# A change to a kernel

A Trainium2 kernel in raw Bass. Each change is traced through the code before it is run; then its result is given, and at the end why.

## The inputs

From the reference program:

~~~python
D_MODEL = 1024
BATCH = 1
SEQ = 512
DEPTH = 1
DEC_BATCH = 8
DEC_SEQ = 1
PAST_LEN = 2048
PAGE_SIZE = 128
MLA_HEADS = 16
Q_LORA = 384
KV_LORA = 256
NOPE_DIM = 64
ROPE_DIM = 32
V_DIM = 64
ROPE_THETA = 10000.0
Q_BLOCK = 128
SM_SCALE = 1.0 / math.sqrt(NOPE_DIM + ROPE_DIM)
SSM_EXPAND = 2
D_INNER = SSM_EXPAND * D_MODEL
SSM_HEAD_DIM = 64
SSM_HEADS = D_INNER // SSM_HEAD_DIM
SSM_GROUPS = 8
HEADS_PER_GROUP = SSM_HEADS // SSM_GROUPS
D_STATE = 128
CONV_W = 4
CONV_DIM = D_INNER + 2 * SSM_GROUPS * D_STATE
SSD_CHUNK = 128
D_FF = 4 * D_MODEL
EPS = 1e-6
IN_SPLITS = (Q_LORA, KV_LORA, ROPE_DIM, D_INNER, CONV_DIM, SSM_HEADS, D_MODEL, D_MODEL)
D_IN_PROJ = sum(IN_SPLITS)
kernel_name = "hybrid_mla_ssd_gated_decode_step"
~~~

The reference program's inputs, by name, type and shape:

~~~text
x_prompt: float32 [1, 512, 1024]
x_sample: float32 [8, 1, 1024]
cache_kv_latent: float32 [1, 160, 128, 256]
cache_k_rope: float32 [1, 160, 128, 32]
state_ssm: float32 [1, 8, 32, 64, 128]
state_conv: float32 [1, 8, 3, 4096]
page_table: int32 [8, 16]
w_in: float32 [1, 1024, 8896]
g_pre_mix: float32 [1, 1024]
g_q: float32 [1, 384]
w_uq: float32 [1, 384, 16, 96]
g_kv: float32 [1, 256]
w_uk: float32 [1, 256, 16, 64]
w_uv: float32 [1, 256, 16, 64]
w_conv: float32 [1, 4, 4096]
b_conv: float32 [1, 4096]
dt_bias: float32 [1, 32]
a_log: float32 [1, 32]
d_skip: float32 [1, 32]
g_ssm: float32 [1, 2048]
w_br_attn: float32 [1, 1024, 1024]
w_br_ssm: float32 [1, 2048, 1024]
w_out: float32 [1, 1024, 1024]
g_post_mix: float32 [1, 1024]
g_pre_mlp: float32 [1, 1024]
w_up: float32 [1, 1024, 4096]
w_down: float32 [1, 4096, 1024]
g_post_mlp: float32 [1, 1024]
~~~

## The kernel

This version passes the check below. Parts that the changes do not touch are left out, as marked.

~~~python
import numpy as np
import concourse.bass as bass
from concourse import mybir
from contextlib import ExitStack
F32 = mybir.dt.float32
F32R = mybir.dt.float32r
I32 = mybir.dt.int32
ALU = mybir.AluOpType
ACT = mybir.ActivationFunctionType
AX = mybir.AxisListType
P = 128
D_MODEL, SEQ, NB = 1024, 512, 8
T = SEQ + NB
HALF = T // 2
PAST, PAGE = 2048, 128
HEADS, Q_LORA, KV_LORA, NOPE, ROPE, V_DIM = 16, 384, 256, 64, 32, 64
D_INNER, SSM_HEADS, GROUPS, STATE, CONV_W = 2048, 32, 8, 128, 4
HPG = SSM_HEADS // GROUPS
CONV_DIM = D_INNER + 2 * GROUPS * STATE
D_FF = 4096
EPS = 1e-6
SM_SCALE = 1.0 / float(np.sqrt(NOPE + ROPE))
NEG = -1e30
CHUNK = 128
NCH = SEQ // CHUNK
KT = D_MODEL // P
# ... lines 27 to 32 stand in the diff
IN_LIN = ["x0", "x1", "b", "c", "z0", "z1"]
HEAD_LIN = ["uq0", "uq1", "uk", "uv", "ql", "bB"]
TAIL_LIN = ["bc"] + [f"s{m}" for m in range(8)]
FIRST_LIN = IN_LIN
STEADY_LIN = HEAD_LIN + ["x0", "sA0", "x1", "bC", "sA1", "b", "sA2", "c", "sA3", "z0", "z1"] + TAIL_LIN
LAST_LIN = HEAD_LIN + ["sA0", "bC", "sA1", "sA2", "sA3"] + TAIL_LIN
FIRST_CH = IN_LIN
STEADY_CH = ["UQ", "UKV"] + IN_LIN + ["SA", "SB"]
LAST_CH = ["UQ", "UKV", "SA", "SB"]
PRE_LIN = ["bcx", "misc", "q0", "q1", "q2", "kv0", "kv1", "bcq", "bckv"]
# ... lines 43 to 46 left out
LIN_OV = LIN_D + NB * len(ROW_LIN)
# ... lines 48 to 52 left out
CH_C = len(PRE_CH)
CH_D = CH_C + len(FIRST_CH) + 7 * len(STEADY_CH) + len(LAST_CH)
CH_OV = CH_D + 2 * NB
# ... lines 56 to 58 left out
N_CHUNKS = CH_G + 8 * 8
# ... lines 60 to 63 left out
        self.index, self.slot, self.turn = index, slot, turn
# ... lines 65 to 68 left out
def looped(base, per, i, k):
    return Place(i * per + (base + k), (base + k) % 2, i * (per // 2) + (base + k) // 2)
def c_place(base, first, steady, last, i, name):
    if isinstance(i, int) and i == 0:
        return fixed(base + first.index(name))
    start = base + len(first)
    if isinstance(i, int) and i == GROUPS:
        return fixed(start + 7 * len(steady) + last.index(name))
# ... lines 77 to 81 left out
class Chain:
    def __init__(self, eng, sem):
        self.eng, self.sem, self.base, self.local, self.i, self.per = eng, sem, 0, 0, 0, 0
    def link(self, ins):
        self.local += 1
        ins.then_inc(self.sem, 1)
        self.eng.wait_ge(self.sem, self.i * self.per + (self.base + self.local))
    def enter(self, i, per):
        self.base += self.local
        self.local, self.i, self.per = 0, i, per
    def leave(self, trips):
        assert self.local == self.per, f"links per iteration: {self.local}, stated {self.per}"
        self.base += trips * self.per
        self.local, self.i, self.per = 0, 0, 0
SMALL = {}
ARENA = 16708
SEMAPHORES = """w_loaded0 w_loaded1 w_split w_used w_hi_done dve_chain act_chain lin_done lin_free
    x_in0 x_in1 x_in2 x_in3 consts_in ones_set pe_gate sp_gate act_gate exp_alog sq_x stat_done rstd_diag norm_val norm_hi act_ready
# ... lines 100 to 104 left out
    oa_hi oa_ready pg_k0 pg_k1 pg_r qb_ready sc_done s_bias s_exp  ga_tanh gb_tanh
    bias_row top_row m_row m_col s_own s_mix p_tr p_row o_lat o_row o_sum o_done olat_hi_s olat_ready ov_hi ov_ready mg_val mg_hi mg_ready
    x_sum mix_sum x2_sum acc_sum mix_sq x_again n_stat n_diag x2_val x2_sq h_val h_hi h_ready relu_a f_hi f_ready acc_sq y_val y_out""".split()
def _lay_small():
    at = 0
# ... lines 110 to 114 left out
N_SMALL = _lay_small()
def build_layer(nc, d, o):
    ctx = ExitStack()
    with ctx:
        def sb(name, shape, dt=F32):
            return ctx.enter_context(nc.sbuf_tensor(name, shape, dt))
        def sem(name):
            return ctx.enter_context(nc.semaphore(name))
# ... lines 123 to 130 left out
        o_attn = sb("o_attn", [P, KT, SEQ])
# ... lines 132 to 135 left out
        small = sb("small", [P, N_SMALL])
        ident = sb("ident", [P, P])
        amask = sb("amask", [P, P])
        smask = sb("smask", [P, P])
        ropet = sb("ropet", [P, T])
        ones = sb("ones", [P, P])
        rows = sb("rows", [P, 2, NCH, SSM_HEADS])
        cs3 = sb("cs3", [SSM_HEADS, SEQ + 16])
        csm = sb("csm", [SSM_HEADS, HPG, CHUNK])
        sdm = sb("sdm", [SSM_HEADS, HPG, 16])
        sdec = sb("sdec", [P, 2, 16])
        dtx = sb("dtx", [P, 2, NB])
        ysum = sb("ysum", [P, NB])
        qlat = sb("qlat", [P, 2, NB, HEADS])
        qpe_s = sb("qpe_s", [P, NB, HEADS])
        kpe_s = sb("kpe_s", [P, NB])
        ckv_s = sb("ckv_s", [P, 2, NB])
        qlb = sb("qlb", [P, 2, 32])
        qpb = sb("qpb", [P, 32])
        olat = sb("olat", [P, 2, NB, HEADS])
        pages = sb("pages", [1, NB * PAGES], I32)
        st = sb("st", [P, 3, 8])
        diag_flat = sb("diag", [P, T])
        diag = diag_flat[:, :].rearrange("p (c t) -> p c t", c=8)
        snb = sb("snb", [P, 3])
        sm = sb("sm", [P, 8])
        sms = sb("sms", [P, 8])
        ahead = sb("ahead", [SSM_HEADS, 1])
        arena = sb("arena", [P, ARENA])
        at = [0]
        def part(n, pat=None, **kw):
            v = arena[:, at[0]:at[0] + n]
            at[0] += n
            assert at[0] <= ARENA, at[0]
            return v.rearrange(pat, **kw) if pat else v
# ... lines 171 to 174 left out
        at[0] = 0
        raw = part(4 * RAWW, "p (k t) -> p k t", k=4)
# ... lines 177 to 180 left out
        sC = cacc_flat[:, 0:NB * STATE].rearrange("p (b n) -> p b n", b=NB)
        sz = part(2 * T, "p (k t) -> p k t", k=2)
        yT = part(2 * T, "p (k t) -> p k t", k=2)
        state = part(256)
        sT = arena[:, at[0]:at[0] + 1024].rearrange("p (b n) -> p b n", b=NB)
# ... lines 186 to 188 left out
        rtmp = arena[:, at[0]:at[0] + T]
        Mt = part(512, "p (h l) -> p h l", h=HPG)
        Cx = part(512, "p (h l) -> p h l", h=HPG)
        xdt = part(256)
        xdte = part(256)
        Brow = part(128)
        V = part(512, "p (c v) -> p c v", c=NCH)
        Pq = part(1024, "p (u s) -> p u s", u=2)
        PT = part(512)
# ... lines 198 to 207 stand in the diff
        own_head = part(HEADS)
        mix_w = part(HEADS)
        sum_w = part(HEADS)
        rl = part(HEADS)
        pnb = part(HEADS)
        srow = part(256)
        at[0] = ARENA - KT * T
        sga = part(KT * T, "p (k t) -> p k t", k=KT)
        tg = diag_flat
        at[0] = 0
# ... lines 218 to 223 left out
        lin = ctx.enter_context(nc.psum_tensor("lin", [P, 2, 2, 512], F32))
        Pb = ctx.enter_context(nc.psum_tensor("Pb", [P, 4, 512], F32))
        def small_of(name, k=0):
            a, _ = SMALL[name]
            return small[:, bass.ds(k + a, 1)] if not isinstance(k, int) else small[:, a + k:a + k + 1]
        def lin_cols(pl, lo=0, hi=P):
            return lin[lo:hi, pl.slot, :, 0:HALF]
        def cols(ap2d):
            return ap2d.rearrange("p (a b) -> p a b", a=2)
        def at_g(ap3, g):
            if isinstance(g, int):
                return ap3[:, g, :]
            return ap3[:, bass.ds(g, 1), :].rearrange("p a b -> p (a b)")
# ... lines 237 to 242 left out
        S = {n: sem(n) for n in SEMAPHORES}
        block = ctx.enter_context(nc.Block())
        @block.sync
        def _(sp):
            def load_chunk(n, slot):
                sp.dma_start(w_stage[:, slot, :],
                             d["wall"][bass.ds(n, 1), :, :].rearrange("a p c -> p (a c)") if not isinstance(n, int)
                             else d["wall"][n, :, :]).then_inc(S[f"w_loaded{slot}"], 16)
            def next_chunk(n, slot):
                sp.wait_ge(S["w_split"], n - 1)
                load_chunk(n, slot)
            def stream(first, last):
                pairs = (last - first) // 2
                for i in range(0, pairs):
                    for j in range(2):
                        next_chunk(i * 2 + (first + j), (first + j) % 2)
                if (last - first) % 2:
                    next_chunk(last - 1, (last - 1) % 2)
            for k in range(4):
                sp.dma_start(x_sb[:, 2 * k:2 * k + 2, :], d["xT"][:, 2 * k:2 * k + 2, :]).then_inc(S[f"x_in{k}"], 16)
            for dst, name in ((small, "small"), (ident, "ident"), (ropet, "ropet"), (amask, "amask"),
                              (smask, "smask"), (pages, "pages")):
# ... lines 265 to 305 stand in the diff
                sp.dma_start(x2[:, 2 * k:2 * k + 2, :], d["xT"][:, 2 * k:2 * k + 2, :]).then_inc(S["x_again"], 16)
            stream(CH_F, N_CHUNKS)
            for k in range(KT):
                sp.wait_ge(S["y_val"], k + 1)
                sp.dma_start(o["yT"][:, k, :], mix[:, k, :]).then_inc(S["y_out"], 16)
            sp.wait_ge(S["y_out"], 16 * KT)
        @block.gpsimd
        def _(pool):
            def split(first, last):
                for i in range(0, (last - first) // 2):
                    for j in range(2):
                        slot = (first + j) % 2
                        pool.wait_ge(S["w_hi_done"], i * 2 + (first + j + 1))
# ... lines 319 to 331 left out
        def _(pe):
# ... lines 333 to 338 left out
            def linear(pl, ch, offs, rhs, opens=True, between=None, rhs_ready=None, at_turn=None):
# ... lines 340 to 343 left out
                def passes(k, of):
                    off, (rh, rl) = offs[k], rhs[k]
                    for w, r, p in of:
                        r = (rh, rl)[r]
                        for hf in range(2):
                            mm = pe.matmul(lin[:, pl.slot, hf, 0:HALF], w[:, ch.slot, off:off + P],
                                           r[:, hf * HALF:(hf + 1) * HALF],
                                           start=(k == 0 and p == 0), stop=(k == n - 1 and p == 2))
                            if opens and k == 0 and p == 0 and hf == 0:
                                open_chunk(ch, mm)
                    return mm
# ... lines 355 to 364 left out
                for k in range(n):
                    mm = passes(k, ((w_lo, 0, 2),))
                mm.then_inc(S["lin_done"], 1)
# ... lines 368 to 371 left out
            def statistics(out, src, n):
                for c in range(8):
                    for k in range(n):
                        mm = pe.matmul(out[:, c:c + 1], src[:, k, TOKT * c:TOKT * (c + 1)], ones[:, 0:1],
                                       start=(k == 0), stop=(k == n - 1))
                return mm
            def broadcast_stat(pl):
                free_slot(pl)
                for hf in range(2):
                    mm = pe.matmul(lin[:, pl.slot, hf, 0:HALF], ones[0:TOKT, :], diag[0:TOKT, 4 * hf:4 * hf + 4, :],
                                   start=True, stop=True)
                mm.then_inc(S["lin_done"], 1)
# ... lines 384 to 393 left out
            for c in range(NCH):
                pe.transpose(Pb[:, 3, 32 * c:32 * c + 32], cs3[:, CHUNK * c:CHUNK * (c + 1)], ident[0:32, 0:32])
            for c in range(NCH):
                tr = pe.transpose(Pb[:, 3, 128 + 32 * c:160 + 32 * c], dtw[0:32, 0, CHUNK * c:CHUNK * (c + 1)],
                                  ident[0:32, 0:32])
# ... lines 399 to 407 left out
            def group(i):
# ... lines 409 to 418 left out
                def scores(u):
# ... lines 420 to 424 left out
                    pe.matmul(Pb[:, pb, q * P:(q + 1) * P], ident[:, :], amask[:, :],
                              start=False, stop=True).then_inc(S["scores"], 1)
                def transposes(u):
                    q, pb = u % 4, u % 2
                    pe.wait_ge(S["prob_ready"], g * 8 + (u + 1))
                    for j in range(q + 1):
                        tr = pe.transpose(Pb[:, 2, j * P:(j + 1) * P], Pq[:, pb, j * P:(j + 1) * P], ident[:, :])
                    tr.then_inc(S["pt_done"], 1)
                def values(u):
                    h, q, pb = u // 4, u % 4, u % 2
                    pe.wait_ge(S["pt_ready"], g * 8 + (u + 1))
                    for j in range(q + 1):
                        mm = pe.matmul(Pb[64 * h:64 * h + 64, pb, 0:P], V[:, j, 64 * h:64 * h + 64],
                                       PT[:, j * P:(j + 1) * P], start=(j == 0), stop=(j == q))
                    mm.then_inc(S["pv_done"], 1)
                def scan_front(c):
# ... lines 441 to 443 left out
                    tok = slice(CHUNK * c, CHUNK * (c + 1))
                    pe.matmul(lin[:, pl.slot, 0, :], ones[0:32, :], csm[:, :, :], start=True, stop=True)
                    for t in range(3):
                        pe.transpose(lin[:, pl.slot, 1, t * P:(t + 1) * P], xc[:, t, tok], ident[:, :])
                    pe.matmul(lin[:, pl.slot, 1, 3 * P:4 * P], xc[:, 2, tok], xc[:, 3, tok],
                              start=True, stop=True).then_inc(S["lin_done"], 1)
                def scan_back(c):
# ... lines 451 to 453 left out
                    for h in range(HPG):
                        out = Pb[64 * (h % 2):64 * (h % 2) + 64, 3, P * (h // 2):P * (h // 2) + P]
                        pe.matmul(out, xdt[:, 64 * h:64 * h + 64], Mt[:, h, :], start=True, stop=(c == 0))
                        if c:
                            pe.matmul(out, state[:, 64 * h:64 * h + 64], Cx[:, h, :], start=False, stop=True)
# ... lines 459 to 468 left out
                for c in range(NCH):
                    for k in range(2):
                        tok = slice(CHUNK * c, CHUNK * (c + 1))
# ... lines 472 to 474 left out
                        for n, (x, w) in enumerate(((a, wh), (a, wl), (b, wh))):
                            mm = pe.matmul(lin[:, pl.slot, 0, c * P:(c + 1) * P], x, w,
                                           start=(k == 0 and n == 0), stop=(k == 1 and n == 2))
                mm.then_inc(S["lin_done"], 1)
# ... lines 479 to 481 left out
                for k in range(2):
                    out = lin[:, pl.slot, 0, 16 * k:16 * k + 16]
                    for n, (w, r) in enumerate(((w_hi, qbd_hi), (w_hi, qbd_lo), (w_lo, qbd_hi))):
                        mm = pe.matmul(out, w[:, ch.slot, 256 + k * P:384 + k * P], r[:, :],
                                       start=(n == 0), stop=(n == 2))
                mm.then_inc(S["lin_done"], 1)
# ... lines 488 to 491 left out
                def on_all(name, k):
                    pl = c_lin(i, name)
                    free_slot(pl)
                    for b in range(NB):
                        mm = pe.matmul(lin[:, pl.slot, b // 4, (b % 4) * P:(b % 4 + 1) * P],
                                       xc[:, k, SAMP0 + 4 * b:SAMP0 + 4 * b + 1].to_broadcast([P, P]), ident[:, :],
                                       start=True, stop=True)
                    mm.then_inc(S["lin_done"], 1)
# ... lines 500 to 527 left out
                broadcast_stat(c_lin(i, "bc"))
                for m in range(8):
                    linear(c_lin(i, f"s{m}"), c_chunk(i, "SA" if m < 4 else "SB"),
                           [(m % 4) * P, 512 + (m % 4) * P], mid_rhs(5, 2), opens=(m % 4 == 0),
                           rhs_ready=(S["g_ready"], g * 2) if m == 0 else None)
            group(0)
            for i in range(1, GROUPS):
                group(i)
            group(GROUPS)
            pe.drain().then_inc(S["groups_over"], 1)
# ... lines 538 to 562 stand in the diff
                pe.matmul(lin[0:1, row_lin(b, "SN").slot, 1, 0:P], sms[:, 0:1], ident[:, :], start=True, stop=True
                          ).then_inc(S["top_row"], 1)
            def row_spread(b):
                pe.wait_ge(S["m_row"], b + 1)
                pe.matmul(lin[:, row_lin(b, "SN").slot, 1, P:P + 1], srow[0:1, 0:P], ones[0:1, 0:1], start=True, stop=True
                          ).then_inc(S["m_col"], 1)
                pe.wait_ge(S["s_exp"], b + 1)
                for i in range(4):
                    tr = pe.transpose(Pb[:, 2, i * P:(i + 1) * P], Pexp[:, i * P:(i + 1) * P], ident[:, :])
                tr.then_inc(S["p_tr"], 1)
            def row_values(b):
                pe.wait_ge(S["p_row"], b + 1)
                pe.wait_ge(S["pg_r"], (b + 1) * (16 * PAGES))
                if b:
                    pe.wait_ge(S["o_done"], b)
                for i in range(4):
                    for n in range(4):
                        mm = pe.matmul(Pb[32 * n:32 * n + 32, 3, 0:256], PTs[:, i, 32 * n:32 * n + 32],
                                       kr[:, 4 * n + i, :], start=(i == 0), stop=(i == 3))
                mm.then_inc(S["o_lat"], 1)
            def row_merge(b):
# ... lines 584 to 589 left out
                for k in range(2):
                    mm = pe.matmul(Pb[:, 3, 256 + 16 * k:272 + 16 * k], ol_sb[:, k * P:(k + 1) * P], mix_w,
                                   start=True, stop=True)
                mm.then_inc(S["o_sum"], 1)
            for b in range(NB):
# ... lines 595 to 597 left out
                linear(row_lin(b, "ga"), fixed(CH_D + 2 * b), K8, act_rhs(),
                       at_turn={3: lambda: row_tops(b), 7: lambda: row_spread(b)})
                linear(row_lin(b, "gb"), fixed(CH_D + 2 * b + 1), K8, act_rhs(), between=lambda: row_values(b))
            row_merge(NB - 1)
# ... lines 602 to 604 left out
            for pr in range(8):
# ... lines 606 to 608 left out
                for k in range(2):
                    off = (pr % 4) * 256 + k * P
                    view = [x[:, k * P:(k + 1) * P].rearrange("p (b h) -> p b h", b=NB)[:, :, 2 * pr:2 * pr + 2]
                            for x in (olat_hi, olat_lo)]
                    for n, (w, r) in enumerate(((w_hi, view[0]), (w_hi, view[1]), (w_lo, view[0]))):
                        mm = pe.matmul(lin[:, pl.slot, 0, 16 * pr:16 * pr + 16], w[:, ch.slot, off:off + P], r,
                                       start=(k == 0 and n == 0), stop=(k == 1 and n == 2))
                        if pr % 4 == 0 and k == 0 and n == 0:
                            open_chunk(ch, mm)
            mm.then_inc(S["lin_done"], 1)
            pe.wait_ge(S["oa_ready"], KT)
# ... lines 620 to 635 left out
            def up(lin_at, ch_at, first=False):
                for j in range(4):
                    linear(lin_at(j), ch_at(j), K8, act_rhs(), rhs_ready=(S["h_ready"], 0) if first and j == 0 else None)
# ... lines 639 to 643 left out
            up(lambda j: fixed(LIN_G + j), lambda j: fixed(CH_G + j), first=True)
# ... lines 645 to 658 left out
        def _(act):
# ... lines 660 to 700 left out
            def group(i):
# ... lines 702 to 704 left out
                hist = d["hist"]
                def history():
                    if has_rest:
                        act.wait_ge(S["xc_ready"], i * 4)
                        act.wait_ge(S["conv_out"], i * 16)
                        act.dma_start(raw[:, :, SAMP0:RAWW],
                                      hist[bass.ds(i, 1)].rearrange("a p k c -> p (a k) c")).then_inc(S["hist_in"], 16)
                    else:
                        act.dma_start(raw[:, :, SAMP0:RAWW], hist[0]).then_inc(S["hist_in"], 16)
                def raw_evac(k, between=None):
# ... lines 715 to 718 left out
                    if has_in:
                        pl = c_lin(i, IN_LIN[k])
                        done(pl)
                        act.activation(raw[:, k, 3:3 + HALF], lin[:, pl.slot, 0, 0:HALF], ACT.Copy)
                        act.activation(raw[:, k, 3 + HALF:3 + SEQ], lin[:, pl.slot, 1, 0:SEQ - HALF], ACT.Copy
# ... lines 724 to 735 left out
                def finish_inputs():
# ... lines 737 to 741 left out
                    act.dma_start(o["convT"][bass.ds(i, 1)].rearrange("a p k c -> p (a k) c") if has_rest
                                  else o["convT"][0], raw[:, :, SEQ:RAWW]).then_inc(S["conv_out"], 16)
                    for t in range(2):
                        if has_rest:
                            act.wait_ge(S[f"st_out{t}"], i * 16)
                        src = d["state"][:, bass.ds(i * 4 + 2 * t, 2), :, :] if has_rest \
                            else d["state"][:, 2 * t:2 * t + 2, :, :]
# ... lines 749 to 766 left out
                for h in range(2):
# ... lines 768 to 770 left out
                    act.activation(qbd_hi[64 * h:64 * h + 64, 8 * h:8 * h + 8], lin[0:64, pl.slot, 1, HALF - NB:HALF],
# ... lines 772 to 778 left out
                act.activation(V[:, 0:2, :], lin[:, pl.slot, 0, 0:256].rearrange("p (c v) -> p c v", c=2), ACT.Copy
# ... lines 780 to 788 left out
                def output_out(u):
                    h, q, pb = u // 4, u % 4, u % 2
                    act.wait_ge(S["pv_done"], g * 8 + (u + 1))
                    act.activation(at_g(o_attn[64 * h:64 * h + 64], g)[:, q * P:(q + 1) * P],
                                   Pb[64 * h:64 * h + 64, pb, 0:P], ACT.Copy).then_inc(S["o_ready"], 1)
                for c in range(NCH):
# ... lines 795 to 799 left out
                    act.activation(Brow[:, :], lin[:, pl.slot, 1, 256:384], ACT.Copy).then_inc(S["a_row"], 1)
                    exponent(u + 1)
                    act.wait_ge(S["a_seg"], g * 4 + (c + 1))
                    act.activation(ecs[:, :, :], lin[:, pl.slot, 0, :].rearrange("p (h l) -> p h l", h=HPG),
# ... lines 804 to 818 left out
                    if c == 0:
                        for t in range(2):
                            act.wait_ge(S["st_new"], g * 2 + (t + 1))
                            act.dma_start(o["stateT"][:, bass.ds(g * 4 + 2 * t, 2), :, :].rearrange(
# ... lines 823 to 827 left out
                act.dma_start(o["ssmT"][bass.ds(g, 1)].rearrange("a p c -> p (a c)"), state[:, :]
# ... lines 829 to 834 left out
                    act.wait_ge(S["g_val"], g * 2 + (t + 1))
                    act.activation(mid_hi[:, 5 + t, :], yT[:, t, :], ACT.Copy).then_inc(S["g_hi"], 1)
                round_chunk(c_chunk(i, "SB"))
                if has_in:
                    finish_inputs()
                else:
                    round_chunk(c_chunk(i, "SB").next())
            group(0)
            for i in range(1, GROUPS):
# ... lines 844 to 854 stand in the diff
            act.wait_ge(S["groups_over"], 3)
# ... lines 856 to 866 stand in the diff
                act.wait_ge(S["s_bias"], b + 1)
                act.activation(Pexp[:, :], Pb[:, b % 2, :], ACT.Exp, bias=sms[:, 1:2], scale=SM_SCALE,
                               accum_out=sms[:, 3:4]).then_inc(S["s_exp"], 1)
                round_chunk(fixed(CH_D + 2 * b + 1))
                act.wait_ge(S["m_col"], b + 1)
                act.activation(sms[:, 4:5], lin[:, pl_of("SN").slot, 1, P:P + 1], ACT.Exp, bias=sms[:, 2:3],
                               scale=-SM_SCALE).then_inc(S["s_mix"], 1)
                act.wait_ge(S["bias_row"], b + 1)
                act.activation(srow[0:1, 192:224], srow[0:1, 160:192], ACT.Exp, scale=SM_SCALE).then_inc(S["s_own"], 1)
                act.wait_ge(S["p_tr"], b + 1)
                act.activation(PTs[:, :, :], Pb[:, 2, :].rearrange("p (i c) -> p i c", i=4), ACT.Copy
                               ).then_inc(S["p_row"], 1)
                done(pl_of("ga"))
                act.activation(cols(at_g(sga, b)), lin_cols(pl_of("ga")), ACT.Tanh, scale=0.5
                               ).then_inc(S["ga_tanh"], 1)
                round_chunk(fixed(CH_D + 2 * b + 2))
# ... lines 883 to 889 stand in the diff
                row(b, False)
            row(NB - 1, True)
            act.wait_ge(S["o_done"], NB)
            act.activation(olat_hi[:, :], olat[:, :, :, :].rearrange("p k b h -> p (k b h)"), ACT.Copy
                           ).then_inc(S["olat_hi_s"], 1)
            round_chunk(fixed(CH_OV + 1))
            round_chunk(fixed(CH_E))
            done(fixed(LIN_OV))
            for h in range(2):
                src = lin[64 * h:64 * h + 64, LIN_OV % 2, 0, 0:128].rearrange("p (k b h) -> p k b h", k=8, h=2)
# ... lines 900 to 944 left out
        def _(dve):
# ... lines 946 to 949 left out
            def inverse_rms(src, mean_scale, signal):
# ... lines 951 to 954 left out
                for _ in range(3):
# ... lines 956 to 958 left out
                dve.tensor_tensor(diag[0:TOKT], repeat(ident[0:TOKT, 0:TOKT], 8), spread(y, TOKT), ALU.mult
                                  ).then_inc(signal, 1)
            def normed(n, src, gain, pl, val, hi_of, lo_of, s_val, s_hi, s_ready, base):
                done(pl)
                def low(k):
                    dve.wait_ge(s_hi, base + k + 1)
                    dve.tensor_tensor(lo_of(k), val(k), hi_of(k).bitcast(F32), ALU.subtract).then_inc(s_ready, 1)
                for k in range(n):
                    dve.scalar_tensor_tensor(cols(val(k)), cols(src(k)), gain(k), lin_cols(pl), ALU.mult, ALU.mult
                                             ).then_inc(s_val, 1)
                    if k:
                        low(k - 1)
                low(n - 1)
                dve.nop().then_inc(S["lin_free"], 1)
            dve.memset(ones[:, :], 1.0).then_inc(S["ones_set"], 1)
            dve.memset(qbd_hi[:, :].bitcast(F32), 0.0)
            dve.memset(qbd_lo[:, :].bitcast(F32), 0.0)
            dve.memset(qlb[:, :, :], 0.0)
            dve.memset(qpb[:, :], 0.0)
            dve.memset(acc[:, :, :], 0.0)
            dve.wait_ge(S["consts_in"], 16 * 6)
            for name in ("conv", "gssm", "gpost"):
                a, n = SMALL[name]
                link(dve.tensor_scalar(small[:, a:a + n], small[:, a:a + n], 0.5, None, ALU.mult))
            dve.wait_ge(S["exp_alog"], 1)
            link(dve.tensor_scalar(ahead[:, :], ahead[:, :], -1.0, None, ALU.mult))
            for k in range(1, 4):
                dve.wait_ge(S["sq_x"], k + 1)
                add = dve.tensor_tensor(sq[:, 0:2, :], sq[:, 0:2, :], sq[:, 2 * k:2 * k + 2, :], ALU.add)
                if k < 3:
                    link(add)
# ... lines 990 to 995 left out
            def softplus():
# ... lines 997 to 1008 left out
                link(dve.tensor_copy(cs3[:, SEQ:SEQ + NB], x_[:, SEQ:T]))
                for c in range(NCH):
                    last = dve.tensor_tensor_scan(cs3[:, CHUNK * c:CHUNK * (c + 1)], m_[:, 0:CHUNK],
                                                  u_[:, CHUNK * c:CHUNK * (c + 1)], 0.0, ALU.mult, ALU.add)
                last.then_inc(S["cs_ready"], 1)
            done(fixed(1))
            link(dve.tensor_tensor(cols(x_sb[64:96, 7, :]), lin_cols(fixed(1), 96, 128), cols(ropet[96:128, :]), ALU.mult))
            link(dve.tensor_tensor(cols(Kt[64:96, 0, :]), lin_cols(fixed(1), 64, 96), cols(ropet[64:96, :]), ALU.mult))
# ... lines 1017 to 1019 left out
            dve.tensor_copy(kpe_s[64:96, :], Kt[64:96, 0, SEQ:T]).then_inc(S["lin_free"], 1)
# ... lines 1021 to 1032 left out
            inverse_rms(Pb[0:TOKT, 0, 0:8], 1.0 / KV_LORA, S["rstd_diag"])
# ... lines 1034 to 1044 left out
            def group(i):
# ... lines 1046 to 1048 left out
                def raw_samples(k):
                    if has_in:
# ... lines 1051 to 1055 left out
                        dve.tensor_copy(raw[:, k, SAMP0 + 3:RAWW:4], lin[:, pl.slot, 1, HALF - NB:HALF]
# ... lines 1057 to 1092 left out
                onehot = ident[0:32, bass.ds(g * 4, 4)]
# ... lines 1094 to 1108 left out
                def scan_front(c):
                    pl = c_lin(i, f"sA{c}")
                    done(pl)
                    tok = slice(CHUNK * c, CHUNK * (c + 1))
                    heads = bass.ds(g * 4, 4)
                    link(dve.tensor_tensor(seg[:, :, :], lin[:, pl.slot, 0, :].rearrange("p (h l) -> p h l", h=HPG),
                                           spread(rows[:, 0, c, heads], CHUNK), ALU.subtract))
                    dve.tensor_tensor(seg[:, :, :], seg[:, :, :], repeat(smask[:, :], HPG), ALU.min
                                      ).then_inc(S["a_seg"], 1)
                    dve.wait_ge(S["a_row"], g * 4 + (c + 1))
                    link(dve.tensor_tensor(xdt[:, :].rearrange("p (h d) -> p h d", h=HPG),
                                           lin[:, pl.slot, 1, 0:256].rearrange("p (h d) -> p h d", h=HPG),
# ... lines 1121 to 1125 left out
                    dve.tensor_tensor(Mt[:, :, :], repeat(lin[:, pl.slot, 1, 384:512], HPG), seg[:, :, :], ALU.mult
# ... lines 1127 to 1131 left out
                def scan_back(c):
# ... lines 1133 to 1137 left out
                    if c == 0:
                        dve.tensor_copy(state[:, :], Pb[:, 3, 256:512]).then_inc(S["state_ready"], 1)
                        dve.wait_ge(S["state_ready"], g * 4 + 1)
                        return
                    link(dve.tensor_tensor(state[:, :].rearrange("p (h d) -> p h d", h=HPG),
                                           state[:, :].rearrange("p (h d) -> p h d", h=HPG),
# ... lines 1144 to 1148 left out
                    dve.tensor_tensor(state[:, :], state[:, :], Pb[:, 3, 256:512], ALU.add
# ... lines 1150 to 1154 left out
                for h in range(2):
                    pl = c_lin(i, f"uq{h}")
                    done(pl)
                    link(dve.tensor_tensor(cols(rtmp[64:96, :]), lin_cols(pl, 96, 128), cols(ropet[96:128, :]), ALU.mult))
                    link(dve.tensor_tensor(cols(Qt[64:96, h, :]), lin_cols(pl, 64, 96), cols(ropet[64:96, :]), ALU.mult))
                    link(dve.tensor_tensor(Qt[64:96, h, :], Qt[64:96, h, :], rtmp[64:96, :], ALU.add))
                    dve.wait_ge(S["qbd_hi_s"], g * 2 + (h + 1))
                    dve.tensor_tensor(qbd_lo[64 * h:64 * h + 64, 8 * h:8 * h + 8],
                                      lin[0:64, pl.slot, 1, HALF - NB:HALF],
                                      qbd_hi[64 * h:64 * h + 64, 8 * h:8 * h + 8].bitcast(F32), ALU.subtract
                                      ).then_inc(S["lin_free"], 1)
                    dve.tensor_copy(qpe_s[64:96, :, bass.ds(g * 2 + h, 1)].rearrange("p b o -> p (b o)"),
# ... lines 1167 to 1174 left out
                dve.tensor_copy(V[:, 2:4, :], lin[:, pl.slot, 0, 256:512].rearrange("p (c v) -> p c v", c=2)
# ... lines 1176 to 1178 left out
                for k in range(2):
                    cp = dve.tensor_copy(qlat[:, k, :, bass.ds(g * 2, 2)],
                                         lin[:, pl.slot, 0, 16 * k:16 * k + 16].rearrange("p (h b) -> p b h", h=2))
# ... lines 1182 to 1193 left out
                bB = lin[:, pl.slot, :, :].rearrange("p a (b n) -> p (a b) n", b=4)
# ... lines 1195 to 1202 left out
                def sample_y(t):
# ... lines 1204 to 1207 left out
                    bC = lin[:, pl.slot, :, :].rearrange("p a (b n) -> p (a b) n", b=4)
# ... lines 1209 to 1264 left out
                        silu(2 + m // 4)
            group(0)
            for i in range(1, GROUPS):
                group(i)
            group(GROUPS)
            dve.drain().then_inc(S["groups_over"], 1)
            for k in range(KT):
                dve.wait_ge(S["oa_hi"], k + 1)
                dve.tensor_tensor(mid_lo[:, k, 0:SEQ], o_attn[:, k, :], mid_hi[:, k, 0:SEQ].bitcast(F32), ALU.subtract
# ... lines 1274 to 1284 stand in the diff
                link(dve.tensor_tensor(pnb, Pb[:, 3, 304:320], rl, ALU.mult))
                for k in range(2):
                    link(dve.tensor_tensor(olat[:, k, b, :], Pb[:, 3, 256 + 16 * k:272 + 16 * k], rl, ALU.mult))
                    ol = dve.scalar_tensor_tensor(olat[:, k, b, :], pnb, ckv_s[:, k, b:b + 1], olat[:, k, b, :],
                                                  ALU.mult, ALU.add)
                ol.then_inc(S["o_done"], 1)
            def row(b):
                def pl_of(name):
                    return fixed(LIN_D + b * len(ROW_LIN) + ROW_LIN.index(name))
                dve.wait_ge(S["sc_done"], b + 1)
# ... lines 1295 to 1297 left out
                if b < NB - 1:
# ... lines 1299 to 1303 left out
                link(dve.reduce_max(srow[0:1, 128:160], lin[0:1, slot, 1, 0:P].rearrange("p (n h) -> p h n", n=4), AX.X))
                dve.tensor_tensor(srow[0:1, 0:P].rearrange("p (n h) -> p n h", n=4),
                                  repeat(lin[0:1, slot, 0, 0:32], 4), repeat(srow[0:1, 128:160], 4), ALU.max
                                  ).then_inc(S["m_row"], 1)
                dve.wait_ge(S["m_row"], b + 1)
                dve.tensor_tensor(srow[0:1, 160:192], lin[0:1, slot, 0, 0:32], srow[0:1, 0:32], ALU.subtract
# ... lines 1310 to 1317 left out
                dve.wait_ge(S["o_lat"], b + 1)
# ... lines 1319 to 1322 left out
            for n in range(4):
                link(dve.tensor_copy(own_head[32 * n:32 * n + 32, :], ident[32 * n:32 * n + 32, 32 * n:32 * n + HEADS]))
            queries(0)
            for b in range(NB):
                row(b)
            row_out(NB - 1)
# ... lines 1329 to 1331 left out
            for h in range(2):
                dve.wait_ge(S["ov_hi"], h + 1)
                src = lin[64 * h:64 * h + 64, LIN_OV % 2, 0, 0:128].rearrange("p (k b h) -> p k b h", k=8, h=2)
# ... lines 1335 to 1393 left out
            def down(lin_at, last=False):
                for m in range(8):
# ... lines 1396 to 1399 left out
                    if last and m:
                        square_sum(m - 1)
                if last:
# ... lines 1403 to 1409 left out
            la = LIN_G + 76
            up(lambda k: fixed(la + k), 1, 7)
            down(lambda k: fixed(la + 4 + k))
            down(lambda k: fixed(la + 12 + k), last=True)
            dve.wait_ge(S["n_stat"], 3)
            inverse_rms(Pb[0:TOKT, 0, 0:8], 1.0 / D_MODEL, S["n_diag"])
            pl = fixed(LIN_H)
            done(pl)
            for k in range(KT):
# ... lines 1419 to 1425 stand in the diff
    return w.reshape(-1, P, w.shape[1]).transpose(1, 0, 2)
def weight_stream(w_in, w_uq, w_uk, w_uv, w_br_attn, w_br_ssm, w_out, w_up, w_down):
    b = np.cumsum([0, Q_LORA, KV_LORA, ROPE, D_INNER, CONV_DIM, SSM_HEADS, D_MODEL, D_MODEL])
    w = {n: w_in[:, b[k]:b[k + 1]] for k, n in enumerate(["q", "kv", "pe", "z", "xbc", "dt", "ga", "gb"])}
    wall = np.zeros((N_CHUNKS, P, 1024), np.float32)
    n = [0]
    def put(*parts):
        at = 0
        for x in parts:
            x = x.reshape(P, -1)
            wall[n[0], :, at:at + x.shape[1]] = x
# ... lines 1437 to 1441 left out
    put(tiles(np.concatenate([w["dt"], np.zeros((D_MODEL, 32), np.float32), pe, pe[:, 16:32], pe[:, 0:16]], axis=1)))
# ... lines 1443 to 1453 left out
    def group_rest(name, g):
        if name == "UQ":
            u = w_uq[:, 2 * g:2 * g + 2, :]
            u = np.concatenate([u, u[:, :, 80:96], u[:, :, 64:80]], axis=2)
            put(tiles(u.reshape(Q_LORA, 256)))
        elif name == "UKV":
            uk = w_uk[:, 2 * g:2 * g + 2, :].reshape(KV_LORA, P)
            uv = w_uv[:, 2 * g:2 * g + 2, :].reshape(KV_LORA, P)
# ... lines 1462 to 1475 left out
    for half in range(2):
        put(*[tiles(w_uv[:, 2 * pr:2 * pr + 2, :].reshape(KV_LORA, P)) for pr in range(4 * half, 4 * half + 4)])
# ... lines 1478 to 1491 left out
    assert n[0] == N_CHUNKS, n
    return wall
def lay_out(x):
    a = {k: np.asarray(v) for k, v in x.items()}
    w = {k: a[k][0] for k in ("w_in", "w_uq", "w_uk", "w_uv", "w_br_attn", "w_br_ssm", "w_out", "w_up", "w_down")}
    out = {"wall": weight_stream(**w)}
    tok = np.concatenate([a["x_prompt"][0], a["x_sample"][:, 0]], axis=0)
    out["xT"] = tiles(tok.T)
    ch = {"x0": 0, "x1": P}
    conv = np.concatenate([a["w_conv"][0], a["b_conv"][0][None]], axis=0).T
# ... lines 1502 to 1507 left out
    small = np.zeros((P, N_SMALL), np.float32)
    for name, (at, n) in SMALL.items():
        if name in vec:
            small[:, at:at + n] = vec[name].reshape(n, P).T
    small[0:32, SMALL["dtbias"][0]] = a["dt_bias"][0]
    small[0:32, SMALL["alog"][0]] = a["a_log"][0]
    at, n = SMALL["conv"]
    small[:, at:at + n] = conv[chan].transpose(2, 0, 1, 3).reshape(P, n)
    out["small"] = small
    i = np.arange(P)
    out["ident"] = np.eye(P, dtype=np.float32)
    out["amask"] = np.where(i[None, :] <= i[:, None], 0, NEG).astype(np.float32)
    out["smask"] = np.where(i[:, None] <= i[None, :], 0, NEG).astype(np.float32)
    half = ROPE // 2
    inv = (np.float32(10000.0) ** (-np.arange(half, dtype=np.float32) / np.float32(half))).astype(np.float32)
    pos = np.concatenate([np.arange(SEQ), np.full(NB, PAST)]).astype(np.float32)
    ang = (inv[:, None] * pos[None, :]).astype(np.float32)
    rt = np.zeros((P, T), np.float32)
    rt[64:80] = rt[80:96] = np.cos(ang)
    rt[96:112] = -np.sin(ang)
    rt[112:128] = np.sin(ang)
    out["ropet"] = rt
# ... lines 1530 to 1537 stand in the diff
    out["hist"] = hist.reshape(GROUPS, P, 4, 4 * NB)
    out["state"] = a["state_ssm"][0]
    return {k: np.ascontiguousarray(v) for k, v in out.items()}, chan
def give_back(r, chan):
    y = r["yT"].transpose(2, 1, 0).reshape(T, D_MODEL)
    kv = r["kvT"].transpose(2, 1, 0).reshape(T, KV_LORA)
    pe = r["kpeT"].T
    conv = np.zeros((CONV_DIM, RAWW - SEQ), np.float32)
    conv[chan.reshape(-1)] = r["convT"].transpose(0, 2, 1, 3).reshape(-1, RAWW - SEQ)
    rows = conv[:, 3:].reshape(CONV_DIM, NB, 4)[:, :, 1:4]
    ssm = r["ssmT"].reshape(GROUPS, STATE, HPG, 64).transpose(0, 2, 3, 1).reshape(SSM_HEADS, 64, STATE)
# ... lines 1549 to 1552 left out
def build(nc, arrays):
    d = {n: nc.dram_tensor("in_" + n, arrays[n].shape, mybir.dt.from_np(arrays[n].dtype), kind="ExternalInput").ap()
         for n in INS}
    o = {n: nc.dram_tensor("out_" + n, tuple(shape), F32, kind="ExternalOutput").ap() for n, shape in OUTS.items()}
    build_layer(nc, d, o)
def kernel(**inputs):
# ... lines 1559 to 1563 left out
    r = run_bass_kernel_spmd(nc, [{"in_" + n: arrays[n] for n in INS}], core_ids=[0])
    return give_back({n: r.results[0]["out_" + n] for n in OUTS}, chan)
~~~

## The check

Each version is built for the chip and then run in the instruction-level simulator with its race detector on. The run must end, and the outputs must be finite and agree with the reference within bounds. A version can fail by a data race, a semaphore race, a deadlock, NaN or inf, wrong values, a read of memory that it has not written, or a refusal by the build. The simulator fills memory that was never written with NaN and refuses most reads of bytes that still belong to an earlier tile.

## Change 1, to the kernel above

~~~diff
--- before.py
+++ after.py
@@ -27,6 +27,7 @@
 TOKT = 65
 N_PHYS = 160
 PAGES = PAST // PAGE
+KPAGE = KV_LORA + ROPE
 RAWW = 3 + SEQ + 4 * NB
 CONVW = RAWW - 3
 SAMP0 = SEQ + 3
@@ -198,10 +199,8 @@
         sS = part(2048, "p (t b n) -> p t b n", t=2, b=NB)
         Qt = part(2 * T, "p (h t) -> p h t", h=2)
         at[0] = 0
-        kT0 = part(PAGES * 256, "p (j c) -> p j c", j=PAGES)
-        kT1 = o_attn[:, :, :].rearrange("p k t -> p (k t)").rearrange("p (j c) -> p j c", j=PAGES)
-        kr = part(PAGES * 256, "p (j c) -> p j c", j=PAGES)
-        ropek = part(PAGES * PAGE, "p (j t) -> p j t", j=PAGES)
+        kT = [part(PAGES * KPAGE, "p (j c) -> p j c", j=PAGES) for _ in range(2)]
+        kr = o_attn[:, :, :].rearrange("p k t -> p (k t)").rearrange("p (j c) -> p j c", j=PAGES)
         Pexp = part(PAST // 4)
         PTs = part(512, "p (i c) -> p i c", i=4)
         ol_sb = part(256)
@@ -265,41 +264,45 @@
                 sp.dma_start(dst[:, :], d[name]).then_inc(S["consts_in"], 16)
             load_chunk(0, 0)
             load_chunk(1, 1)
-            def load_keys(b, odd, latents=range(PAGES), ropes=range(PAGES)):
-                lo = 64 + 32 * odd
-                for j in sorted(set(latents) | set(ropes)):
-                    page = sp.value_load(pages[0:1, bass.ds(b * PAGES + j, 1)], min_val=0, max_val=N_PHYS - 1)
-                    if j in latents:
-                        sp.dma_start((kT0, kT1)[odd][:, j, :],
-                                     d["cache"][bass.ds(page, 1), :, 0:256].rearrange("a p c -> p (a c)")
-                                     ).then_inc(S[f"pg_k{odd}"], 16)
-                    if j in ropes:
-                        sp.dma_start(ropek[lo:lo + 32, j, :],
-                                     d["rope"][bass.ds(page, 1), :, :].rearrange("a p c -> p (a c)")
-                                     ).then_inc(S[f"pg_k{odd}"], 16)
+            page_regs = [sp.alloc_register(f"sp_page{q}") for q in range(4)]
+            def load_pages(b, first, last, dst, lo, hi, landed):
+                for j in range(first, last):
+                    if j == first or j % 4 == 0:
+                        end = min(last, j // 4 * 4 + 4)
+                        sp.load(page_regs[:end - j], pages[0:1, b * PAGES + j:b * PAGES + end])
+                        base = j
+                    page = sp.snap(page_regs[j - base], min_val=0, max_val=N_PHYS - 1)
+                    sp.dma_start(dst[:, j, :], d["cache"][bass.ds(page, 1), :, lo:hi].rearrange("a p c -> p (a c)")
+                                 ).then_inc(landed, 16)
+            def load_keys(b, first, last):
+                load_pages(b, first, last, kT[b % 2], 0, KPAGE, S[f"pg_k{b % 2}"])
+            def load_rows(b, first, last):
+                load_pages(b, first, last, kr, KPAGE, KPAGE + 256, S["pg_r"])
             stream(2, CH_D - 1)
-            assert PAGES // 2 * 256 <= 4 * RAWW
+            assert 7 * KPAGE <= 4 * RAWW
             sp.wait_ge(S["xc_ready"], 4 * GROUPS)
             sp.wait_ge(S["conv_out"], 16 * GROUPS)
-            load_keys(0, 0, range(PAGES // 2), ())
+            load_keys(0, 0, 7)
             for n in range(CH_D - 1, CH_D + 2):
                 next_chunk(n, n % 2)
             sp.wait_ge(S["groups_over"], 3)
             for n in ("st_out0", "st_out1", "state_out"):
                 sp.wait_ge(S[n], 16 * GROUPS)
             sp.wait_ge(S["kpe_out"], 16)
-            load_keys(0, 0, range(PAGES // 2, PAGES), range(PAGES // 2, PAGES))
+            load_keys(0, 7, 12)
             sp.wait_ge(S["oa_ready"], KT)
-            load_keys(1, 1)
-            for j in range(2):
-                next_chunk(CH_D + 2 + j, (CH_D + j) % 2)
-            for i in range(1, NB // 2):
-                for odd in range(2):
-                    sp.wait_ge(S["sc_done"], i * 2 + (odd - 1))
-                    sp.sem_inc(S["sp_gate"], 1)
-                    load_keys(i * 2 + odd, odd)
-                    for j in range(2):
-                        next_chunk(i * 4 + (CH_D + 2 * odd + j), (CH_D + j) % 2)
+            load_rows(0, 0, 8)
+            load_keys(1, 0, PAGES)
+            for b in range(NB - 1):
+                if b + 2 < NB:
+                    sp.wait_ge(S["sc_done"], b + 1)
+                    load_keys(b + 2, 0, 8)
+                next_chunk(CH_D + 2 * b + 2, CH_D % 2)
+                if b + 2 < NB:
+                    load_keys(b + 2, 8, PAGES)
+                next_chunk(CH_D + 2 * b + 3, (CH_D + 1) % 2)
+                sp.wait_ge(S["o_lat"], b + 1)
+                load_rows(b + 1, 0, 8)
             stream(CH_OV, CH_F)
             sp.wait_ge(S["lin_free"], LIN_OV)
             for k in range(4):
@@ -538,25 +541,27 @@
             def row_lin(b, name):
                 return fixed(LIN_D + b * len(ROW_LIN) + ROW_LIN.index(name))
             def row_scores(b):
-                odd, bank = b % 2, b % 2
-                lo = 64 + 32 * odd
+                bank = b % 2
                 pe.wait_ge(S["qb_ready"], b + 1)
                 pl = row_lin(b, "SN")
                 free_slot(pl)
                 for k in range(2):
                     pe.matmul(lin[0:1, pl.slot, 0, 0:32], snb[:, k:k + 1], qlb[:, k, :], start=(k == 0), stop=False)
-                pe.matmul(lin[0:1, pl.slot, 0, 0:32], snb[lo:lo + 32, 2:3], qpb[lo:lo + 32, :], start=False, stop=True
+                pe.matmul(lin[0:1, pl.slot, 0, 0:32], snb[64:96, 2:3], qpb[64:96, :], start=False, stop=True
                           ).then_inc(S["lin_done"], 1)
-                pe.wait_ge(S[f"pg_k{odd}"], (b // 2 + 1) * (32 * PAGES))
+                pe.wait_ge(S[f"pg_k{b % 2}"], (b // 2 + 1) * (16 * PAGES))
                 if b >= 2:
                     pe.wait_ge(S["s_exp"], b - 1)
                 for k in range(2):
                     for n in range(4):
                         pe.matmul(Pb[32 * n:32 * n + 32, bank, :], qlb[:, k, :],
-                                  (kT0, kT1)[odd][:, 4 * n:4 * n + 4, k * P:(k + 1) * P], start=(k == 0), stop=False)
-                for n in range(4):
-                    mm = pe.matmul(Pb[32 * n:32 * n + 32, bank, :], qpb[lo:lo + 32, :],
-                                   ropek[lo:lo + 32, 4 * n:4 * n + 4, :], start=False, stop=True)
+                                  kT[bank][:, 4 * n:4 * n + 4, k * P:(k + 1) * P], start=(k == 0), stop=False)
+                for q in range(4):
+                    rows_q = slice(32 * q, 32 * q + 32)
+                    for n in range(4):
+                        mm = pe.matmul(Pb[32 * n:32 * n + 32, bank, :].rearrange("p (i t) -> p i t", i=4)[:, :, rows_q],
+                                       qpb[rows_q, :], kT[bank][rows_q, 4 * n:4 * n + 4, 256:KPAGE],
+                                       start=False, stop=True)
                 mm.then_inc(S["sc_done"], 1)
             def row_tops(b):
                 pe.wait_ge(S["s_bias"], b + 1)
@@ -844,11 +849,16 @@
                 group(i)
             group(GROUPS)
             act.drain().then_inc(S["groups_over"], 1)
+            page_regs = [act.alloc_register(f"act_page{q}") for q in range(4)]
+            def load_pages(b, first, last, dst, lo, hi, landed):
+                for j in range(first, last):
+                    if j % 4 == 0:
+                        act.load(page_regs, pages[0:1, b * PAGES + j:b * PAGES + j + 4])
+                    page = act.snap(page_regs[j % 4], min_val=0, max_val=N_PHYS - 1)
+                    act.dma_start(dst[:, j, :], d["cache"][bass.ds(page, 1), :, lo:hi].rearrange("a p c -> p (a c)")
+                                  ).then_inc(landed, 16)
             def load_rows(b, first, last):
-                for j in range(first, last):
-                    page = act.value_load(pages[0:1, bass.ds(b * PAGES + j, 1)], min_val=0, max_val=N_PHYS - 1)
-                    act.dma_start(kr[:, j, :], d["cache"][bass.ds(page, 1), :, 256:512].rearrange("a p c -> p (a c)")
-                                  ).then_inc(S["pg_r"], 16)
+                load_pages(b, first, last, kr, KPAGE, KPAGE + 256, S["pg_r"])
             for k in range(KT):
                 act.wait_ge(S["lin_done"], LIN_D)
                 act.activation(mid_hi[:, k, 0:SEQ], o_attn[:, k, :], ACT.Copy).then_inc(S["oa_hi"], 1)
@@ -856,11 +866,9 @@
             for n in ("st_out0", "st_out1", "state_out", "conv_out"):
                 act.wait_ge(S[n], 16 * GROUPS)
             act.wait_ge(S["kpe_out"], 16)
-            for j in range(PAGES // 2):
-                page = act.value_load(pages[0:1, j:j + 1], min_val=0, max_val=N_PHYS - 1)
-                act.dma_start(ropek[64:96, j, :], d["rope"][bass.ds(page, 1), :, :].rearrange("a p c -> p (a c)")
-                              ).then_inc(S["pg_k0"], 16)
-            load_rows(0, 0, PAGES)
+            load_pages(0, 12, PAGES, kT[0], 0, KPAGE, S["pg_k0"])
+            act.wait_ge(S["oa_ready"], KT)
+            load_rows(0, 8, PAGES)
             def row(b, last):
                 def pl_of(name):
                     return fixed(LIN_D + b * len(ROW_LIN) + ROW_LIN.index(name))
@@ -883,7 +891,7 @@
                 if not last:
                     act.wait_ge(S["o_lat"], b + 1)
                     act.sem_inc(S["act_gate"], 1)
-                    load_rows(b + 1, 0, PAGES)
+                    load_rows(b + 1, 8, PAGES)
                 done(pl_of("gb"))
                 act.activation(cols(tg[:, :]), lin_cols(pl_of("gb")), ACT.Tanh, scale=0.5).then_inc(S["gb_tanh"], 1)
             for b in range(0, NB - 1):
@@ -1274,11 +1282,11 @@
                                   ).then_inc(S["oa_ready"], 1)
             dve.wait_ge(S["groups_over"], 3)
             def queries(b):
-                lo = 64 + 32 * (b % 2)
                 dve.tensor_copy(qlb[:, :, 0:HEADS], qlat[:, :, b, :])
-                dve.tensor_copy(qpb[lo:lo + 32, 0:HEADS], qpe_s[64:96, b, :])
+                for q in range(4):
+                    dve.tensor_copy(qpb[32 * q:32 * q + 32, 0:HEADS], qpe_s[64:96, b, :])
                 dve.tensor_copy(snb[:, 0:2], ckv_s[:, :, b])
-                dve.tensor_copy(snb[lo:lo + 32, 2:3], kpe_s[64:96, b:b + 1]).then_inc(S["qb_ready"], 1)
+                dve.tensor_copy(snb[64:96, 2:3], kpe_s[64:96, b:b + 1]).then_inc(S["qb_ready"], 1)
             def row_out(b):
                 dve.wait_ge(S["o_sum"], b + 1)
                 link(dve.reciprocal(rl, Pb[:, 3, 288:304]))
@@ -1419,7 +1427,7 @@
                 link(dve.scalar_tensor_tensor(cols(mix[:, k, :]), cols(acc[:, k, :]), small_of("gpostmlp", k),
                                               lin_cols(pl), ALU.mult, ALU.mult))
                 dve.tensor_tensor(mix[:, k, :], mix[:, k, :], x2[:, k, :], ALU.add).then_inc(S["y_val"], 1)
-INS = ["wall", "xT", "small", "ident", "amask", "smask", "ropet", "pages", "cache", "rope", "hist", "state"]
+INS = ["wall", "xT", "small", "ident", "amask", "smask", "ropet", "pages", "cache", "hist", "state"]
 OUTS = {"yT": [P, KT, T], "kvT": [P, 2, T], "kpeT": [ROPE, T], "convT": [GROUPS, P, 4, RAWW - SEQ],
         "ssmT": [GROUPS, P, 256], "stateT": [NB, SSM_HEADS, 64, STATE]}
 def tiles(w):
@@ -1530,8 +1538,9 @@
     out["pages"] = a["page_table"].reshape(1, -1)
     c = a["cache_kv_latent"][0]
     out["cache"] = np.concatenate([c.transpose(0, 2, 1).reshape(N_PHYS, 2, P, PAGE).transpose(0, 2, 1, 3)
-                                   .reshape(N_PHYS, P, 256), c], axis=2)
-    out["rope"] = a["cache_k_rope"][0].transpose(0, 2, 1)
+                                   .reshape(N_PHYS, P, 256),
+                                   a["cache_k_rope"][0].reshape(N_PHYS, 4, 32, ROPE).transpose(0, 1, 3, 2)
+                                   .reshape(N_PHYS, P, 32), c], axis=2)
     past = a["state_conv"][0]
     hist = np.zeros((GROUPS, P, 4, NB, 4), np.float32)
     hist[..., 0:3] = past.transpose(2, 0, 1)[chan].transpose(0, 2, 1, 3, 4)
~~~

### Trace

1. The diff, in order.
 - KPAGE = 256 + 32 = 288 is added.
 - Arena: `kT` becomes two parts of 16*288. `kr` moves to `o_attn`. `kT0`, `kT1` and `ropek` go.
 - SP: register page loads are added, with `load_keys` and `load_rows`. The row loop has a new order and `sp_gate` is no longer incremented. Semaphores touched include `pg_k0`, `pg_k1`, `pg_r`, `sc_done`, `o_lat`, `w_split`.
 - PE: the sample rope term uses partitions 64:96. The wait becomes 16*PAGES. The rope scores become 4 row slices times 4 column groups into Pb bank b%2.
 - ACT: register loads, key pages 12..15 of row 0, a wait on `oa_ready`, and value pages 8..15.
 - DVE: `qpb` is written in four quadrants, `snb` at 64:96.
 - Host: `rope` leaves INS and `cache` grows to 544 columns.

2. Space and aliasing. `kT[0]` is columns 0..4608 and `kT[1]` is 4608..9216. Pexp, PTs and ol_sb end at 10496; five 16-column parts and srow end at 10832. `sga` starts at 16708 - 4160 = 12548, so no overlap. `o_attn` holds 8*512 = 4096 = 16*256, the exact size of `kr`.

3. Does the early load leave `raw`? Seven pages take 2016 columns and `raw` has 4*547 = 2188. It follows `xc_ready` 32 and `conv_out` 128. Pages 7..11 follow `groups_over` 3 and the output waits, and the ACT share follows the same kind of waits. Nothing escapes.

4. Is `o_attn` still read when `kr` lands? ACT reads slice k and increments `oa_hi`; DVE waits for it, reads the slice and increments `oa_ready`. SP and ACT both wait `oa_ready` >= 8 before writing `kr`. Both readers are covered. At the end, x2 loads wait `lin_free` >= LIN_OV, which includes row 7's `gb`. `row_values(7)` runs between that linear's passes, so its reads precede `lin_done`.

5. Page registers. `load_keys(0,0,7)`: j=0 loads four, j=4 has end 7 and loads three with base 4. `load_keys(0,7,12)`: j=7 has end 8 and loads one with base 7; j=8 loads four with base 8. ACT starts at 12 or 8, both multiples of 4, so `page_regs[j % 4]` is right. Each use passes through `snap`, before the next register load. Indices are correct.

6. Semaphore totals. Row 0 keys: 7 + 5 + 4 = 16 pages, 256 on `pg_k0`, matching (0//2+1)*256. Row 1: 16 pages by SP, 256. Row 2 keys are issued after `sc_done` >= 1, which PE raises only after the 256 wait, so they cannot fill row 0's count. Rows 3 and 7 follow `sc_done` 2 and 6 likewise. `pg_r` for row b is 8 pages from SP plus 8 from ACT, total 256(b+1); both next batches wait `o_lat` >= b+1. The Trainium skill warns that partial DMA counts prove nothing when transfers share a semaphore; here every wait takes the full total of what may be in flight.

7. Can SP deadlock? Trip b=0: `sc_done` 1, keys 2 pages 0..7, chunk CH_D+2 (needs chunk CH_D split), keys 8..15, chunk CH_D+3 (needs CH_D+1 split, rounded by ACT after `s_exp` of row 0), then `o_lat` 1. `row_values(0)` needs `pg_r` 256 and chunk CH_D+1, both already issued. Trip 3 loads keys 5 and chunks CH_D+8 and CH_D+9, then value rows 4. Trip 6 loads no keys, then chunks CH_D+14 and CH_D+15 and rows 7. The next chunk is CH_OV. Keys for b+1 were issued one trip earlier, so a score call ahead of `row_values(b)` would also find them. No cycle shows. `sp_gate` has no printed waiter; left-out lines could not be checked.

8. Layout of the rope columns. Host partition 32q+r, column t holds rope r of token 32q+t. PE reads `kT[bank][rows_q, 4n:4n+4, 256:288]`, shape [32,4,32], and writes columns i*128+32q+t. Token order agrees. Each such column gets two latent passes (k=0 starting the bank) and one rope pass with stop; all 512 columns are covered by q=0..3. Values agree. The value slice 288:544 is the untransposed cache.

9. `qpb` and `snb`. DVE copies `qpe_s[64:96]` to bases 0, 32, 64 and 96; columns 16..31 keep the zeros of the memset. The last copy carries `qb_ready` behind them in DVE's queue. `dve.wait_ge(S["sc_done"], b + 1)` stands before the next `queries` in the row. The sample term pairs `snb[64:96, 2:3]` with `qpb[64:96]`, both fresh.

10. Do the rope matmuls collide in PSUM? The operands start at partitions 0, 32, 64, 96 with K=32 and M=32. The tile of (q,n) is therefore (32q, 32n). For b=0 all sixteen write bank 0. (0,3) at tile (0,96) is followed directly by (1,0) at tile (32,0), another row tile in the same bank; (0,0) and (1,0) write the same quadrant, bank 0 partitions 0..31, at columns 0..31 and 32..63 of each page. No semaphore stands between them. The former rope matmuls all used one row tile in a given row, 64 or 96.

11. Does queue order protect step 10? The Trainium skill's TensorE page says matmuls of different row groups run concurrently in the array, starting about 4 ns apart, while starts and ends stay in program order. Its PSUM page says different row tiles may not access one PSUM bank at the same time and that software must order them; measured same-quadrant writes raise the collision at four or more fp32 columns. These write 128 columns each. Completion order alone does not keep streams apart. For b=1 and b=7 the same happens in bank 1. The preceding K=128 latent passes occupy all row groups, so the new exposure is among the q slices. Whether the detector models this tile concurrency is not settled by printed lines.

12. Weighing. Counts, layout, space, page indices and reuse of `o_attn` close. The one open finding is the unordered sequence of four row tiles into one bank, present in every row. The forecast is a PSUM bank conflict, with real doubt whether the simulator reports it; if it treats PE writes as serial, the version would pass.

Verdict before the run: it fails with a data race (chance of passing: 50 in 100).

### Result

The version failed with a data race.

~~~text
PsumBankConflict: PSUM bank conflict (core 0): PE WRITE(Pb) and the earlier PE WRITE(Pb) both use PSUM bank 4, partitions 0-31, and nothing orders them: the earlier instruction is PE instruction #5210 and engine PE is only synchronized with PE instructions through #5198. PSUM collision: two Tensor Engine matmuls from different row tiles (stationary operands at SBUF partitions 0 and 32, tiling mode 32x32) write the same PSUM bank quadrant (partitions 0-31 and 0-31) without ordering. The PE array runs different row tiles of one tiling mode concurrently; on trn2 this is NRT error 1004 (PSUM_COLLISION) at 4 or more fp32 columns per matmul and silently wrong sums at 1-2 columns.
Prior Instruction I-8328 :  PE Matmult out=[dt.float32@Pb_set:[[2048, 32], [128, 4], [1, 32]]] in=[dt.float32@arena_set+256:[[16708, 32], [288, 4], [1, 32]], dt.float32@qpb_set:[[32, 32], [1, 32]]] start_tensor_calc=False stop_tensor_calc=True tile_size=(32, 32) tile_position=(0, 0) 
Current Instruction I-8332 :  PE Matmult out=[dt.float32@Pb_set+32:[[2048, 32], [128, 4], [1, 32]]] in=[dt.float32@arena_set+534912:[[16708, 32], [288, 4], [1, 32]], dt.float32@qpb_set+1024:[[32, 32], [1, 32]]] start_tensor_calc=False stop_tensor_calc=True tile_size=(32, 32) tile_position=(32, 0) 
~~~

## Trying a fix

Step 10 found it: the message's #5210 and I-8332, stationary `qpb` at partitions 0 and 32, are (q,n) = (0,0) and (1,0), both writing `Pb` quadrant 0-31. A repair can make PE wait for each `q` slice's completion before the next; one semaphore keeps the page layout.

~~~diff
--- before.py
+++ after.py
@@ -104,5 +104,5 @@
     pt_done pt_ready pv_done o_ready csm_ready a_row a_seg a_exp b_ready y_done state_ready state_out
     yg_ready sqg_ready g_stat g_diag g_val g_hi g_ready z_tanh groups_over
-    oa_hi oa_ready pg_k0 pg_k1 pg_r qb_ready sc_done s_bias s_exp  ga_tanh gb_tanh
+    oa_hi oa_ready pg_k0 pg_k1 pg_r qb_ready sc_done rope_q s_bias s_exp  ga_tanh gb_tanh
     bias_row top_row m_row m_col s_own s_mix p_tr p_row o_lat o_row o_sum o_done olat_hi_s olat_ready ov_hi ov_ready mg_val mg_hi mg_ready
     x_sum mix_sum x2_sum acc_sum mix_sq x_again n_stat n_diag x2_val x2_sq h_val h_hi h_ready relu_a f_hi f_ready acc_sq y_val y_out""".split()
@@ -559,8 +559,12 @@
                 for q in range(4):
                     rows_q = slice(32 * q, 32 * q + 32)
+                    if q:
+                        pe.wait_ge(S["rope_q"], 3 * b + q)
                     for n in range(4):
                         mm = pe.matmul(Pb[32 * n:32 * n + 32, bank, :].rearrange("p (i t) -> p i t", i=4)[:, :, rows_q],
                                        qpb[rows_q, :], kT[bank][rows_q, 4 * n:4 * n + 4, 256:KPAGE],
                                        start=False, stop=True)
+                    if q < 3:
+                        mm.then_inc(S["rope_q"], 1)
                 mm.then_inc(S["sc_done"], 1)
             def row_tops(b):
~~~

Each row adds three increments to `rope_q`, and its waits ask for 3b+1, 3b+2 and 3b+3, each already issued earlier in PE's queue, so no deadlock arises. Matmuls complete in order, so waiting for n = 3 covers all four column tiles. `sc_done` keeps its count. One more semaphore should fit. The main doubt is a hidden fault: `own_head` and its neighbours moved within the arena, where left-out group views may still be in use. Chance of passing: 80 in 100.

The patched version stopped with an error in the simulator.

~~~text
RuntimeError: I-8333: start=False matmul into Pb outside an open accumulation group in that PSUM bank (none started, already stopped, or the data belongs to another group): missing start=True?
~~~

### A second try, on top of the first

The first fault is gone: the run now gets past the bank conflict, and a second one that it hid shows. Slice q = 0 issues four rope matmuls, formerly I-8328 to I-8331, and I-8332 was (1,0). The added wait likely takes one number, which makes I-8333 the (1,0) matmul. Per column group n, the latent pass k = 0 opens the group over the bank, k = 1 adds to it, and rope slice q = 0 ends it, since change 1 writes `start=False, stop=True` for every q. Slice 1 then adds outside an open group, although its columns are disjoint from those of slice 0. A repair can keep each group open until its last slice; `start=True` in later slices would instead overwrite the latent sums.

~~~diff
--- before.py
+++ after.py
@@ -564,5 +564,5 @@
                         mm = pe.matmul(Pb[32 * n:32 * n + 32, bank, :].rearrange("p (i t) -> p i t", i=4)[:, :, rows_q],
                                        qpb[rows_q, :], kT[bank][rows_q, 4 * n:4 * n + 4, 256:KPAGE],
-                                       start=False, stop=True)
+                                       start=False, stop=(q == 3))
                     if q < 3:
                         mm.then_inc(S["rope_q"], 1)
~~~

Each quadrant's group now runs start at k = 0, five passes without stop or start in the middle, and stop at q = 3, so every rope matmul finds it open. The row tiles stay ordered by `rope_q`. The doubt is whether stopping on a quarter of the columns closes all 512; the refusal of slice 1 suggests that it does. The arena's moved row views remain a smaller risk, and values should agree. Chance of passing: 80 in 100.

The patched version passed the check.

The run confirms both tries together in the simulator; the patched version was not run on a chip. The patch cures the fault and keeps the 288-column page layout, giving up the overlap of neighbouring `q` slices. No other printed place needs the same mend. In the second forecast, "five passes without stop or start in the middle" is false: four stand there, k = 1 and q = 0 to 2. The doubt about the arena rested on left-out lines.

## Why change 1 failed

Two rules decide the case. Writes from different row tiles of one tiling mode into one bank and quadrant need an order that software supplies, as step 11 takes from the PSUM page; disjoint columns do not help. That page measured the error on silicon, so a chip would be harmed too. In the passing kernel each row's rope matmuls all used one row tile, `lo` = 64 or 96.

The second rule is the simulator's: as its message puts it, these `start=False` matmuls need a group still open in their bank. Each column group has one group, shared by all 512 columns, so a `stop=True` on 128 of them ends it for the rest. Before the change the one rope matmul of each `n` covered all 512 columns and was the last, so its stop was right. On a chip the stop flag has no observable effect, so that slip would not have changed the sums there.

The trace in hindsight. The forecast was right, by the true cause. Steps 10 and 11 named the pair and the rule, and the result settles the doubt in steps 11 and 12: the detector does model concurrent row tiles.

One fault went unseen. Step 8 noted a "rope pass with stop" for each column but did not ask whether the first slice's stop ends the group that the other three still need. The race stopped the run before that could show. For the same reason step 12's last clause is false: had the simulator treated PE writes as serial, the version would still have stopped, at slice 1's `start=False` matmul outside an open group.

Step 7 left `sp_gate` open and did not see where PE calls `row_scores`; step 9 relied on the unprinted place of the later `queries` call. The patched version leaves those lines unchanged and passed, which settles them for the simulator only.

To carry over. When matmuls use only part of the array's rows and their operands start at different partitions, check whether matmuls from different row tiles write the same quadrant of a PSUM bank with nothing ordering them, even at disjoint columns. For the simulator, check also that only the last matmul of an accumulation group carries the stop, even where its matmuls write different columns.
